# Two transformer layers with convolution, latent, sparse and cross attention branches

A Trainium2 kernel in Tile, and a series of changes to it. Each change is traced through the code, then its result is given.

The kernel runs two layers over 512 tokens of width 1024, keeping the normalised activations transposed in `hTh` and `hTl` as a high and a low part, so that `mm3` builds each product from three matmuls. `fm_blocks` loads weights in pairs of 128 columns into `raw` tiles, `unit` splits them into `wh` and `wl`, and `fm_steps` accumulates eight steps into a PSUM bank. In `mix`, the generator `work` supplies projections, compression and convolution steps as filler between attention units, and `until` makes a unit wait for the names in `done`. Tags with a fixed number of slots hold all tiles: a tile takes a free slot at its first write, and program-order dependencies on its bytes order the engines. The feed-forward part keeps extra copies `hlow` and `hhigh` of the normalised tokens, from which `token_sums` forms combinations of token and feature quarters.

## The inputs

The reference program's inputs, by name, type and shape:

~~~text
x: float32 [1, 512, 1024]
mem: float32 [1, 256, 1024]
positions: int32 [1, 512]
rel_bias: float32 [32, 8]
norm_mix: float32 [2, 1024]
norm_xattn: float32 [2, 1024]
norm_mem: float32 [2, 1024]
norm_ffn: float32 [2, 1024]
norm_final: float32 [1024]
w_in: float32 [2, 1024, 6104]
conv_w: float32 [2, 31, 512]
conv_b: float32 [2, 512]
conv_ln_g: float32 [2, 512]
conv_ln_b: float32 [2, 512]
w_branch_conv: float32 [2, 512, 1024]
cmp_pos_k: float32 [2, 32, 64]
cmp_w1_k: float32 [2, 2048, 256]
cmp_b1_k: float32 [2, 256]
cmp_w2_k: float32 [2, 256, 64]
cmp_pos_v: float32 [2, 32, 64]
cmp_w1_v: float32 [2, 2048, 256]
cmp_b1_v: float32 [2, 256]
cmp_w2_v: float32 [2, 256, 64]
w_branch_nsa: float32 [2, 512, 1024]
mla_norm_q: float32 [2, 384]
mla_norm_kv: float32 [2, 256]
w_uq: float32 [2, 384, 768]
w_ukv: float32 [2, 256, 1024]
w_branch_mla: float32 [2, 512, 1024]
w_out: float32 [2, 1024, 1024]
w_xq: float32 [2, 1024, 512]
w_xkv: float32 [2, 1024, 1024]
w_xo: float32 [2, 512, 1024]
w_gate_up: float32 [2, 1024, 5632]
w_down: float32 [2, 2816, 1024]
~~~

## The kernel

This version passes the check below. Parts that the changes do not touch are left out, as marked.

~~~python
import math
from contextlib import ExitStack, nullcontext
from functools import partial
from itertools import chain, cycle, islice, product as pairs
import concourse.bass as bass
import concourse.tile as tile
from concourse import mybir
from concourse._compat import with_exitstack
F32 = mybir.dt.float32
F32R = mybir.dt.float32r
I32 = mybir.dt.int32
AF = mybir.ActivationFunctionType
OP = mybir.AluOpType
PSUM = bass.MemoryType.PSUM
DRAM = bass.MemoryType.DRAM
L = 2
T = 512
D = 1024
NT = T // 128
KD = D // 128
MEM = 256
EPS = 1e-6
NEG = -1e30
CH = 512
TAPS = 31
HEADS = 8
NCMP = 31
FFN = 2816
NBIAS = 640
Z_A, Z_B, Z_Q = 0, 512, 1024
Z_KC, Z_VC, Z_KS, Z_VS, Z_KW, Z_VW = 1536, 1664, 1792, 1920, 2048, 2176
Z_G, Z_CQ, Z_CKV, Z_KR = 2304, 2328, 2712, 2968
Z_M = 3032
def pieces(value, bits, n):
    out = []
    for _ in range(n - 1):
        e = math.frexp(value)[1]
        step = 2.0 ** (e - bits)
        part = math.floor(value / step) * step
        out.append(part)
        value -= part
    return out + [value]
@with_exitstack
def kernel_body(ctx, tc, x, mem, positions, rel_bias, norm_mix, norm_xattn, norm_mem, norm_ffn, norm_final,
# ... lines 45 to 50 left out
    low = ctx.enter_context(tc.tile_pool(name="low", bufs=1))
    cst = ctx.enter_context(tc.tile_pool(name="cst", bufs=1))
    sb = ctx.enter_context(tc.tile_pool(name="sb", bufs=1))
    odd = ctx.enter_context(tc.tile_pool(name="odd", bufs=1))
    ps = ctx.enter_context(tc.tile_pool(name="ps", bufs=1, space=PSUM))
    dr = ctx.enter_context(tc.tile_pool(name="dr", bufs=1, space=DRAM))
    BUFS = {"op": 36, "P": 6, "PTh": 2, "PTl": 2, "raw": 2, "wh": 3, "wl": 3, "o8": 1, "u": 2, "ca": 4, "BT": 2,
            "st": 16, "st2": 8, "gB": 1, "vec": 1, "kc": 1, "vc": 1, "g24": 1, "rst": 1, "vT": 1, "gm": 2}
    PBUFS = {"mm": 3, "pv": 1, "s": 2, "t": 2}
    ODD = {"u", "st2", "vT", "g24", "rst"}
    def new(tag, shape=(128, 512), dt=F32, name=None):
        return (odd if tag in ODD else sb).tile(list(shape), dt, name=name or tag, tag=tag, bufs=BUFS[tag])
    def bank(tag, name=None):
        return ps.tile([128, 512], F32, name=name or f"ps_{tag}", tag=tag, bufs=PBUFS[tag])
    def f(ap):
        return ap.bitcast(F32)
    end = object()
    def mm3(o, lh, ll, rh, rl, start, stop):
        nc.tensor.matmul(o, lh, rh, start=start, stop=False)
        nc.tensor.matmul(o, lh, rl, start=False, stop=False)
        tick(nc.tensor.matmul(o, ll, rh, start=False, stop=stop))
    def hilo(hi, lo, src, scale=None):
        if scale is None:
            nc.scalar.copy(hi, src)
            nc.vector.tensor_tensor(lo, src, f(hi), op=OP.subtract)
        else:
            nc.scalar.activation(hi, src, AF.Copy, scale=scale)
            nc.vector.scalar_tensor_tensor(lo, src, scale, f(hi), op0=OP.mult, op1=OP.subtract)
    def load(parts):
        raw = new("raw", (128, 2048))
        for view, src in parts(raw):
            nc.sync.dma_start(view, src)
        return raw
    def unit(src, shape):
        n = math.prod(shape)
        h = new("wh", (128, 1024), F32R)
        l = new("wl", (128, 1024), F32R)
        names = " ".join("abc"[:len(shape)])
        kw = dict(zip("abc", shape))
        hv = h[:, :n].rearrange(f"p ({names}) -> p {names}", **kw) if len(shape) > 1 else h[:, :n]
        lv = l[:, :n].rearrange(f"p ({names}) -> p {names}", **kw) if len(shape) > 1 else l[:, :n]
        hilo(hv, lv, src)
        return hv, lv
    def fm_blocks(w, cols, kt):
        per = 2048 // (kt * 128)
        for i in range(0, len(cols), per):
            c = cols[i:i + per]
            n = len(c)
            def parts(raw):
                rv = raw[:, :kt * n * 128].rearrange("p (k c) -> p k c", k=kt)
                j = 0
                while j < n:
                    e = j + 1
                    while e < n and c[e] == c[e - 1] + 128:
                        e += 1
                    yield (rv[:, :, j * 128:e * 128],
                           w[:, c[j]:c[j] + (e - j) * 128].rearrange("(k p) c -> p k c", p=128))
                    j = e
            raw = load(parts)
            rv = raw[:, :kt * n * 128].rearrange("p (k c) -> p k c", k=kt)
            for j in range(n):
                yield unit(rv[:, :, j * 128:(j + 1) * 128], (kt, 128))
    def fm_steps(o, wu, xs, kt, cols=((0, 512),)):
        wh, wl = wu
        for c0, c1 in cols:
            for k in range(kt):
                yield
                xh, xl = xs(k)
                mm3(o[:, c0:c1], wh[:, k, :], wl[:, k, :], xh[:, c0:c1], xl[:, c0:c1], k == 0, k == kt - 1)
    def run(steps):
        for _ in steps:
            pass
    def fm_gemm(*args):
        run(fm_steps(*args))
    mhalf = low.tile([128, 8], F32, name="mhalf")
    nc.vector.memset(mhalf, -0.5)
    warm = low.tile([128, 8], F32, name="warm")
    seen = low.tile([128, 1], F32, name="seen")
# ... lines 129 to 131 left out
    pos_i = low.tile([128, NT], I32, name="pos_i")
    pos_f = low.tile([128, NT], F32, name="pos_f")
    freq = low.tile([128, 56], F32, name="freq")
    ident = cst.tile([128, 128], F32, name="ident")
    ones = cst.tile([128, 128], F32, name="ones")
# ... lines 137 to 140 left out
    xd = dr.tile([T, D], F32, name="xd")
    vd = dr.tile([HEADS, NBIAS], F32, name="vd")
    md = dr.tile([4, 128, 2 * MEM], F32, name="md")
    hTh = cst.tile([128, KD, T], F32R, name="hTh")
    hTl = cst.tile([128, KD, T], F32R, name="hTl")
    def hx(k):
        return hTh[:, k, :], hTl[:, k, :]
    def rows_bcast(src, n):
        return bass.AP(tensor=src.tensor, offset=src.offset, ap=[[0, 128], [1, n]])
    def load_gain(vec):
        g = new("gB", (128, D))
        nc.scalar.dma_start(g, rows_bcast(vec, D))
        return g
# ... lines 154 to 170 left out
    def square(ss, halves, hn, i):
        hn[i] = new("P", name="hn")
        nc.scalar.activation(hn[i], halves[i], AF.Square, scale=1.0 / 32.0, accum_out=ss[:, i:i + 1])
    def second_squared(halves):
        ss, hn = new("st", (128, 8), name="ss"), {}
        square(ss, halves, hn, 1)
        return ss, hn
    def norm_rows(halves, g, begun=None):
        ss, hn = begun or (new("st", (128, 8), name="ss"), {})
        for i in range(2):
# ... lines 181 to 190 left out
    def turn(src, n):
        tp = bank("t")
        for c in range(n):
            nc.tensor.transpose(tp[:, c * 128:(c + 1) * 128], src[:, c * 128:(c + 1) * 128], ident)
        return tp
    def norm_to_hT(halves, g, t, keep=None):
        for turned in norm_then_turn(halves, g, t, keep):
            turned(None)
    def norm_then_turn(halves, g, t, keep=None, begun=None):
        def turned(i, h, product):
            with tc.issue_after(product.ins) if product else nullcontext():
                tp = turn(h, 4).rearrange("p (k c) -> p k c", k=4)
            if keep is not None:
                for dst, k in keep[i]:
                    nc.scalar.copy(dst[:, :, t * 128:(t + 1) * 128], tp[:, k:k + dst.shape[1], :])
            hilo(hTh[:, 4 * i:4 * i + 4, t * 128:(t + 1) * 128], hTl[:, 4 * i:4 * i + 4, t * 128:(t + 1) * 128], tp)
        return [partial(turned, i, h) for i, h in enumerate(norm_rows(halves, g, begun))]
    def turn_next(turns):
        for turned in turns.pop(0) if turns else ():
            turned(latest["product"])
    def first_tokens(x, g, raws):
        keep = tc.keep_in_program_order
        factors, hn, banks, ws = {}, {}, {}, {}
        def factor(t):
# ... lines 215 to 221 left out
            factors[t] = r[:, 1:2]
        def normed(t, c):
            keep(nc.vector.scalar_tensor_tensor(hn[t][c], x(t)[c], factors[t], g[:, c * 512:(c + 1) * 512],
                                                op0=OP.mult, op1=OP.mult))
        def kept_split(hi, lo, src):
            keep(nc.scalar.copy(hi, src))
            keep(nc.vector.tensor_tensor(lo, src, f(hi), op=OP.subtract))
        def turned(t, c):
            k, s = slice(4 * c, 4 * c + 4), slice(t * 128, (t + 1) * 128)
            kept_split(hTh[:, k, s], hTl[:, k, s], turn(hn[t][c], 4).rearrange("p (k c) -> p k c", k=4))
        def weights(i):
            h, lo = (new(w, (128, 1024), F32R)[:, 0:688].rearrange("p (k c) -> p k c", k=2) for w in ("wh", "wl"))
            kept_split(h, lo, raws[i // 2][:, i % 2 * 2:i % 2 * 2 + 2, :])
            return [(2 * i + j, h[:, j, :], lo[:, j, :]) for j in range(2)]
# ... lines 236 to 258 left out
    def show(name, ap, view=None):
        if dbg is not None and name in dbg:
            dst = dbg[name] if view is None else view(dbg[name])
            nc.sync.dma_start(dst, ap)
    cosT = cst.tile([128, NT, 32], F32, name="cosT")
    sinT = cst.tile([128, NT, 32], F32, name="sinT")
    nsinT = cst.tile([128, NT, 32], F32, name="nsinT")
# ... lines 266 to 302 left out
    def back(ap, first, step, n):
        return bass.AP(tensor=ap.tensor, offset=ap.offset + first, ap=[list(x) for x in ap.ap[:-1]] + [[-step, n]])
    def tm_gemm(accs, units, ks, kt, ahead, turns):
        held = []
        def run(group, t):
            for k, wh, wl in group:
                xh, xl = ks(k)
                xh, xl = xh[:, t * 128:(t + 1) * 128], xl[:, t * 128:(t + 1) * 128]
                o = accs[t][:, 0:wh.shape[-1]]
                nc.tensor.matmul(o, xh, wh, start=k == 0, stop=False)
                nc.tensor.matmul(o, xh, wl, start=False, stop=False)
                latest["product"] = nc.tensor.matmul(o, xl, wh, start=False, stop=k == kt - 1)
# ... lines 315 to 322 left out
        for t in range(NT):
            for g in held:
                run(g, t)
            yield t
    def stack_q(dst, src, odd, scale):
        a, b = (slice(64, 128), slice(0, 64)) if odd else (slice(0, 64), slice(64, 128))
        nc.scalar.activation(dst[a], src[a], AF.Copy, scale=scale)
        nc.vector.scalar_tensor_tensor(dst[b], src[a], scale, f(dst[a]), op0=OP.mult, op1=OP.subtract)
    def stack_k(da, db, src, second):
        r = slice(64, 128) if second else slice(0, 64)
        o = slice(0, 64) if second else slice(64, 128)
        nc.scalar.copy(da[r], src[r])
        nc.scalar.copy(da[o], src[r])
        nc.vector.tensor_tensor(db[r], src[r], f(da[r]), op=OP.subtract)
        nc.scalar.copy(db[o], db[r])
    def summed(l):
        W, V = w_gate_up[l], w_down[l]
        n, rows = FFN - 256, 64
        up = {i: dr.tile([512, n], F32, name=f"up{l}_{i}") for i in (0, 2)}
        down = {i: dr.tile([128, FFN // 256, 512], F32, name=f"down{l}_{i}") for i in range(4)}
        def added(s, w):
            for dst, src in ((0, w[1][0]), (2, w[0][0]), (1, w[0][0]), (3, w[0][1])):
                if dst in s:
                    yield s[dst], src, None
            for dst, src in ((0, w[1][1]), (2, w[1][0]), (1, s[0]), (3, s.get(1))):
                if dst in s:
                    yield s[dst], src, OP.add
        def steps():
            for r, c in pairs(range(0, 512, rows), (0, n // 2)):
                yield from added({i: t[r:r + rows, c:c + n // 2] for i, t in up.items()},
                                 [[W[q + r:q + r + rows, o + 256 + c:o + 256 + c + n // 2] for q in (0, 512)]
                                  for o in (0, FFN)])
            for j in range(FFN // 256):
                yield from added({i: t[:, j, :] for i, t in down.items()},
                                 [[V[(2 * j + e) * 128:(2 * j + e + 1) * 128, o:o + 512] for e in range(2)]
                                  for o in (0, 512)])
        return up, down, steps()
    latest = {}
    paced = {"due": 0.0, "rate": 0.0, "issued": 0, "steps": iter(())}
    def tick(product):
        latest["product"] = product
        paced["due"] += paced["rate"]
        if paced["due"] >= 1.0:
            paced["due"] -= 1.0
            for dst, src, op in islice(paced["steps"], 1):
                paced["issued"] += 1
                d = nc.gpsimd.dma_start(dst, src, accum_op=op) if op else nc.gpsimd.dma_start(dst, src)
                tc.add_manual_dep(d.ins, product.ins.name, mybir.DependencyInfo(
                    mybir.DependencyClass.Sync, mybir.DependencyReason.DATA), reason="paced")
    def mix(l, x_src, g_mix, x_now, more_x, spill_x, turns):
        W = w_in[l]
        def tm_load(k0, n=4, between=lambda: None):
            def parts(raw):
                rv = raw[:, :4 * 344].rearrange("p (k c) -> p k c", k=4)
                for k in range(0, 4, n):
                    for j, c0, c1 in ((0, Z_VS, Z_KW), (128, Z_VW, Z_CQ), (280, Z_KR, Z_M)):
                        yield (rv[:, k:k + n, j:j + c1 - c0],
                               W[(k0 + k) * 128:(k0 + k + n) * 128, c0:c1].rearrange("(k p) c -> p k c", p=128))
                    if k == 0:
                        between()
            return load(parts)[:, :4 * 344].rearrange("p (k c) -> p k c", k=4)
        paced["rate"] = 0.17
        if l == 0:
            tm_raw = [tm_load(0, 2, lambda: more_x((1,)))]
            more_x((2, 3))
            tm_raw.append(tm_load(4))
        else:
            tm_raw = []
            places = latest["places"]
            new("raw", (128, 2048))
            for k0 in range(0, KD, 2):
                rv = next(places)[:, :2 * 344].rearrange("p (k c) -> p k c", k=2)
                for j, c0, c1 in ((0, Z_VS, Z_KW), (128, Z_VW, Z_CQ), (280, Z_KR, Z_M)):
# ... lines 396 to 434 left out
        V = [new("op", (128, 4, 128), F32R, name="V") for t in range(NT)]
# ... lines 436 to 454 left out
        us = [None] * 4
        def conv_steps(m):
            for i, wu in enumerate(fm_blocks(W, [Z_A + m * 128, Z_B + m * 128], KD)):
                p = bank("mm")
                yield from fm_steps(p, wu, hx, KD)
                if i == 0:
                    pa = p
            u = new("u", (128, T + TAPS - 1))
            nc.gpsimd.memset(u[:, 0:TAPS - 1], 0.0)
            th = new("ca", name="th")
            nc.scalar.activation(th, p, AF.Tanh, scale=0.5)
            nc.vector.scalar_tensor_tensor(u[:, TAPS - 1:], th, 1.0, pa, op0=OP.add, op1=OP.mult)
            c = us[m] = new("ca", name="ca")
            tc.cur_priority += 100000
            nc.vector.tensor_scalar(c, u[:, 0:T], cw[:, m, 0:1], cb[:, m:m + 1], op0=OP.mult, op1=OP.add)
            for j in range(1, TAPS):
                nc.vector.scalar_tensor_tensor(c, u[:, j:j + T], cw[:, m, j:j + 1], c, op0=OP.mult, op1=OP.add)
            tc.cur_priority -= 100000
# ... lines 473 to 481 left out
        for t in range(NT):
            nc.tensor.transpose(tp[0:64, t * 128:(t + 1) * 128], krot[:, t * 64:(t + 1) * 64], ident)
        stack_k(kpe[0], kpe[1], tp, False)
        if l == 0:
            bias_rows()
        lat = []
        sq = []
        for i, wu in enumerate(fm_blocks(W, [Z_CQ, Z_CQ + 128, Z_CQ + 256, Z_CKV, Z_CKV + 128], KD)):
            p = bank("mm")
            fm_gemm(p, wu, hx, KD)
            q = new("P", name="sq")
            nc.scalar.activation(q, p, AF.Square, scale=(384 if i < 3 else 256) ** -0.5)
            if i in (0, 3):
                sq.append(q)
            else:
                nc.vector.tensor_tensor(sq[-1], sq[-1], q, op=OP.add)
            lat.append((new("op", dt=F32R), new("op", dt=F32R)))
            hilo(lat[i][0], lat[i][1], p, gl[:, i:i + 1])
        cqT, ckvT = lat[:3], lat[3:]
        X = {}
        K2 = {}
        Q2 = [None] * HEADS
        blocks = fm_blocks(W, [Z_KC, Z_KS, Z_KW, Z_Q, Z_VC] + [Z_Q + 128 * i for i in range(1, 4)], KD)
        def projected(then, *args):
            p = bank("mm")
            yield from fm_steps(p, next(blocks), hx, KD)
            then(p, *args)
        def windows(p, i):
            if i == 0:
                xt = new("o8", (128, 16, 2, 64), F32R, name="xt")
                xt = [xt[:, 0:8], xt[:, 8:16]]
            else:
                xt = [new("BT", (128, 8, 2, 64), F32R, name="xt") for _ in range(2)]
            for k in range(2):
                nc.gpsimd.memset(f(xt[k][:, :, :, 2 * NCMP:]), 0.0)
            xf = new("gB", (128, 2, 512), name="xf")
            for g in range(2):
# ... lines 519 to 529 left out
        def stacked_keys(p, b):
            for g in range(2):
                K2[b, g] = (new("op", dt=F32R), new("op", dt=F32R))
                stack_k(*K2[b, g], p, g == 1)
        def stacked_queries(p, h):
            for o in range(2):
                Q2[h + o] = new("op", dt=F32R)
                stack_q(Q2[h + o], p, o == 1, 0.125)
# ... lines 538 to 543 left out
        def compress_in(i):
# ... lines 545 to 556 left out
            for k in range(16):
                if k % 8 == 0:
                    raw = load(lambda raw: [(raw.rearrange("p (k c) -> p k c", k=8),
                                             w1[k * 128:(k + 8) * 128, :].rearrange("(k p) c -> p k c", p=128))])
                    rv = raw.rearrange("p (k c) -> p k c", k=8)
                if k % 2 == 0:
                    wh, wl = w[k % 4:k % 4 + 2]
                    hilo(wh, wl, rv[:, k % 8:k % 8 + 2, :])
                    yield
                x = X[i][k // 8][:, k % 8, :, :]
                nc.tensor.matmul(p[:, 0:256], x, wh[:, k % 2, :], start=k == 0, stop=False)
                nc.tensor.matmul(p[:, 0:256], x, wl[:, k % 2, :], start=False, stop=k == 15)
        def compress_out(i):
            p, b1 = hidden[i]
            both = new("gB", (128, 2, 512), name="h1")
            h1, u = (both[0:64, c, 0:256] for c in range(2))
            nc.vector.tensor_tensor(h1[0:nt], p[0:nt, 0:256], b1[0:nt], op=OP.add)
            nc.vector.tensor_tensor(h1[0:nt], h1[0:nt], p[64:64 + nt, 0:256], op=OP.add)
            nc.vector.tensor_tensor(u[0:nt], h1[0:nt], h1[0:nt], op=OP.mult)
            nc.vector.scalar_tensor_tensor(u[0:nt], u[0:nt], 1.0 / 0.044715, h1[0:nt], op0=OP.add, op1=OP.mult)
            nc.scalar.activation(u[0:nt], u[0:nt], AF.Tanh, scale=0.044715 * math.sqrt(2.0 / math.pi))
            nc.vector.scalar_tensor_tensor(h1[0:nt], u[0:nt], 1.0, h1[0:nt], op0=OP.add, op1=OP.mult)
            yield
            tp = bank("mm")
            for k in range(2):
                nc.tensor.transpose(tp[:, k * 64:k * 64 + nt], h1[0:nt, k * 128:(k + 1) * 128], ident[0:nt, 0:nt])
            tv = tp[:, 0:128].rearrange("p (k c) -> p k c", k=2)[:, :, 0:nt]
            hT = new("P", (128, 2, 2, 64), F32R, name="hT")
            hilo(hT[:, 0, :, 0:nt], hT[:, 1, :, 0:nt], tv, 0.5)
            w2 = (cmp_w2_k, cmp_w2_v)[i][l].rearrange("(k p) c -> p k c", p=128)
            n = 64 * (2 - i)
            raw = load(lambda raw: [(raw[:, 0:2 * n].rearrange("p (k c) -> p k c", k=2)[:, :, c:c + 64], w2)
                                    for c in range(0, n, 64)])
            wh, wl = unit(raw[:, 0:2 * n].rearrange("p (k c) -> p k c", k=2), (2, n))
            yield
            o = bank("mm")
            if i == 0:
                for k in range(2):
                    mm3(o[:, 0:nt], wh[:, k, :], wl[:, k, :], hT[:, 0, k, 0:nt], hT[:, 1, k, 0:nt], k == 0, k == 1)
                ov = o[:, 0:nt].rearrange("p (g c) -> p g c", g=2)
                hilo(kc[:, 0, :, 0:NCMP], kc[:, 1, :, 0:NCMP], ov)
            else:
# ... lines 599 to 608 left out
        def pump(n):
            for _ in range(n):
                next(filler, None)
        def until(part):
            while part not in done:
                next(filler)
        def braid(main, other):
            while True:
                for _ in range(2):
                    if next(main, end) is end:
                        return
                    yield
                if next(other, end) is not end:
                    yield
# ... lines 623 to 683 left out
        def head_scores(h):
            P = [None] * NT
            for i in range(NT - 1, -1, -1):
                n = (i + 1) * 128
                q = slice(i * 128, (i + 1) * 128)
                S = bank("s")
# ... lines 690 to 759 left out
        def split4(src):
            r = []
            for k in range(4):
                r.append((new("op", dt=F32R), new("op", dt=F32R)))
                hilo(r[k][0], r[k][1], src[k])
            return r
# ... lines 766 to 769 left out
            def gate():
                p = bank("mm")
                yield from fm_steps(p, next(blocks), hx, KD)
                gt = new("gm")
                nc.scalar.activation(gt, p, AF.Tanh, scale=0.5)
                ahead.append(gt)
# ... lines 776 to 814 left out
        def compressed_scores(g, i):
# ... lines 816 to 819 left out
            S = bank("s")
# ... lines 821 to 823 left out
            A = new("P", name="Pc")
# ... lines 825 to 844 left out
        def branch_scores(g, i, b, hs):
# ... lines 846 to 853 left out
            P = []
            for h0 in range(0, m, per):
                group = range(h0, min(h0 + per, m))
                S = bank("s")
# ... lines 858 to 878 left out
        def compressed_mix(g, i, P):
# ... lines 880 to 884 left out
            hilo(pc[0:32], pc[32:64], tp[0:32])
            def product():
                until("values")
                pump(2)
                pvs[g, i] = bank("pv")
                nc.tensor.matmul(pvs[g, i], vc[:, g, :], pc, start=True, stop=False)
            yield product
        def branch_mix(g, i, b, hs, P):
            m = len(hs)
            per = 4 // m
            for j0 in range(0, i + 1, per):
# ... lines 896 to 904 left out
                def products(js=js, ph=ph, pl=pl):
                    o = pvs[g, i][:, hs[0] * 128:(hs[0] + m) * 128]
                    last = b == 1 and js[-1] == i and hs[-1] == 3
                    for j in js:
                        c = slice((j - js[0]) * m * 128, (j - js[0] + 1) * m * 128)
                        nc.tensor.matmul(o, V[j][:, 2 * b + g, :], ph[:, c], start=False, stop=False)
                        nc.tensor.matmul(o, V[j][:, 2 * b + g, :], pl[:, c], start=False, stop=last and j == i)
                    if last:
                        mixture(g, i)
                yield products
        def mixture(g, i):
            q = slice(i * 128, (i + 1) * 128)
            pv = pvs[g, i]
            if not o_nsa:
                o_nsa.append(new("o8", (128, 4, T), name="o_nsa"))
            half = new("P", name="oh")
            nc.scalar.copy(half[0:64], pv[64:128])
            hv = half.rearrange("p (m o c) -> p m o c", m=2, o=2)
            vv = pv.rearrange("p (m o c) -> p m o c", m=2, o=2)
            for o in range(2):
                nc.vector.tensor_tensor(o_nsa[0][o * 64:(o + 1) * 64, 2 * g:2 * g + 2, q], vv[0:64, :, o, :],
                                        hv[0:64, :, o, :], op=OP.add)
        def work():
            yield from projected(windows, 0)
            cmp_k, cmp_v = compress_in(0), compress_in(1)
            out_k, out_v = compress_out(0), compress_out(1)
            yield from conv_steps(1)
            yield from braid(projected(stacked_keys, 0), cmp_k)
            yield from braid(projected(stacked_keys, 1), cmp_k)
            yield from cmp_k
            next(out_k)
            yield from projected(stacked_queries, 0)
            next(out_k)
            yield from projected(windows, 1)
            next(out_k)
            yield from projected(stacked_queries, 2)
            done.add("group 0")
            yield from braid(projected(stacked_queries, 4), cmp_v)
            p = bank("mm")
            yield from braid(fm_steps(p, next(blocks), hx, KD), cmp_v)
            yield from cmp_v
            next(out_v)
            stacked_queries(p, 6)
            third = conv_steps(2)
            yield from islice(third, 8)
            next(out_v)
            yield from islice(third, 8)
            next(out_v)
            done.update(("values", "group 1"))
            yield from third
            yield from conv_steps(3)
            jobs = {84 + 3 * t: (conv_stats, t) for t in range(NT)} | {99 + 3 * m: (conv_swish, m) for m in range(4)}
            for n, _ in enumerate(chain(merge_steps(2, w_branch_mla[l], o_mla), merge_steps(0, w_branch_conv[l], cS))):
                if n in jobs:
                    yield
                    job, i = jobs[n]
                    job(i)
                yield
        idle = cycle(("s", "t", "s", "t", "pv"))
        queries(0)
        queries(2)
        kv_raw = load(lambda raw: [(raw.rearrange("p (k c) -> p k c", k=2),
                                    w_ukv[l].rearrange("(k p) c -> p k c", p=128))])
        filler = work()
        means = bank(next(idle))
        for i, q in enumerate(sq):
            for t in range(NT):
                nc.tensor.matmul(means[:, i * 4 + t:i * 4 + t + 1], q[:, t * 128:(t + 1) * 128], ones[:, 0:1],
                                 start=True, stop=True)
        rst = new("rst", (128, 16))
        nc.vector.tensor_scalar(rst[:, 8:16], means[:, 0:8], EPS, None, op0=OP.add)
        nc.gpsimd.tensor_tensor(rst[:, 0:8], rst[:, 8:16], mhalf, op=OP.pow)
        scale = scales()
        qrot = []
        for t in range(NT):
# ... lines 980 to 1013 left out
        def start(n):
            nonlocal started
            while started < min(n, len(units)):
                P = None
# ... lines 1018 to 1025 left out
        def products():
            pass
        for u, (_, mix, args) in enumerate(units):
            scores = start(u + 2 if u < 3 else u + 3)
            for now in mix(*args, ready[u]):
                next(scores, None)
                products()
                products = now
# ... lines 1034 to 1037 left out
        show(f"o_nsa{l}", o_nsa[0])
        run(filler)
        paced["rate"] = 0.17
        run(merge_steps(1, w_branch_nsa[l], split4([o_nsa[0][:, k, :] for k in range(4)])))
        return fin, vT[:, 173:181]
    def raw_halves():
        return cycle([v[:, i] for v in [new("raw", (128, 2, 1024)) for _ in range(2)] for i in range(2)])
    def row_units(w, kt):
        places = raw_halves()
        for k in range(kt):
            v = next(places)
            nc.sync.dma_start(v, w[k * 128:(k + 1) * 128, :])
            h, lo = unit(v, (1024,))
            yield k, h, lo
    def residual(acts, kt, w, xs, after, tail=2, then={}):
        tags = ("t", "t", "s", "s", "mm", "mm", "mm", "pv")
        accs = [bank(tag) for tag in tags]
        held = []
        def tokens(a, t):
            if len(a.shape) == 3:
                return a[:, t // 2, t % 2 * 128:(t % 2 + 1) * 128]
            return a[:, t * 128:(t + 1) * 128]
        def run(group, t):
            for c in range(2):
                for k, wh, wl in group:
                    xh, xl = (tokens(a, t) for a in acts(k))
                    o = accs[2 * t + c]
                    r = slice(c * 512, (c + 1) * 512)
                    nc.tensor.matmul(o, xh, wh[:, r], start=k == 0, stop=False)
                    nc.tensor.matmul(o, xh, wl[:, r], start=False, stop=False)
                    tick(nc.tensor.matmul(o, xl, wh[:, r], start=False, stop=k == kt - 1))
        for u in row_units(w, kt):
            then.get(u[0], lambda: None)()
            held.append(u)
            if len(held) > tail:
                g = [held.pop(0)]
                for t in range(NT):
                    run(g, t)
        for t in range(NT):
            run(held, t)
            for c in range(2):
                nc.vector.tensor_tensor(xs[t][c], xs[t][c], accs[2 * t + c], op=OP.add)
            after(t)
    def load_x(src, xs, tiles=range(NT), queues=(nc.sync, nc.sync)):
        for t in tiles:
            hs = []
            for c in range(2):
                h = new("op", name="x")
                latest["x"] = queues[c].dma_start(h, src[t * 128:(t + 1) * 128, c * 512:(c + 1) * 512])
                hs.append(h)
            xs.append(hs)
        return xs
    def down_residual(W, sums, kept, xs, more_x, before, after, turns, hold):
        N = len(kept)
        low = slice(0, 512), slice(512, 1024)
        quarters = W.rearrange("(j e p) c -> e p j c", e=2, p=128)
        b11, b12, b21, b22 = ([k[e][i] for k in kept] for e in range(2) for i in range(2))
        e11, e21 = ([(k[e][2], k[e][3]) for k in kept] for e in range(2))
        def split(v):
            h, lo = (new("op", (128, 2, 256), F32R, name=n)[:, 0:v.shape[1], :] for n in ("th", "tl"))
            hilo(h, lo, v)
            return h, lo
        def fourth(n):
            v = new("P", (128, 2, 256), name="t2")[:, 0:b11[n].shape[1], :]
            nc.vector.scalar_tensor_tensor(v, b11[n], -1.0, b22[n], op0=OP.mult, op1=OP.subtract)
            return split(v)
        parts = [(quarters[0][:, :, low[0]], lambda n: None), (quarters[1][:, :, low[0]], fourth), (sums[1], lambda n: split(b12[n])),
                 (sums[2], lambda n: split(b21[n])), (quarters[1][:, :, low[1]], lambda n: split(b11[n])),
                 (sums[0], lambda n: split(b22[n])), (sums[3], lambda n: None)]
        tags = (("t", "t"), ("s", "s"), ("mm", "mm"), ("mm", "pv"), ("t", "t"), ("s", "s"), ("mm", "mm"))
        U = [None] * 2
        def add(o, a, b, op=OP.add):
            nc.vector.tensor_tensor(o, a, b, op=op)
        def later(o, a, op=OP.add):
            tc.cur_priority += 100000
            add(o, o, a, op)
            tc.cur_priority -= 100000
        def done(i, t, p):
            x, y = xs[t], xs[2 + t]
            if i == 0:
# ... lines 1118 to 1142 left out
        for i, (w, ahead) in enumerate(parts):
            accs = [bank(tag) for tag in tags[i]]
            then = []
            def run(n, u, t):
                for k in range(u[0].shape[1]):
                    j = 2 * n + k
                    xh, xl = (v[:, k, t * 128:(t + 1) * 128] for v in side[n])
                    nc.tensor.matmul(accs[t], xh, u[0][:, k, :], start=j == 0, stop=False)
                    nc.tensor.matmul(accs[t], xh, u[1][:, k, :], start=False, stop=False)
                    tick(nc.tensor.matmul(accs[t], xl, u[0][:, k, :], start=False, stop=j == nj - 1))
# ... lines 1153 to 1177 left out
            else:
                side = then
    def spill(xs):
        for t in range(NT):
            for c in range(2):
                nc.gpsimd.dma_start(xd[t * 128:(t + 1) * 128, c * 512:(c + 1) * 512], xs[t][c])
# ... lines 1184 to 1193 left out
    for l in range(L):
# ... lines 1195 to 1222 left out
        def mx(k):
            return [w[:, (k % 2) * 256:(k % 2 + 1) * 256] for w in mT[k // 2]]
        g_x = load_gain(norm_xattn[l])
        def normed(t):
            turns.append(norm_then_turn(xs[t], g_x, t))
            if t > 1:
                turn_next(turns)
# ... lines 1230 to 1242 left out
        def queries():
            p = bank("mm")
            fm_gemm(p, next(blocks), hx, KD)
            qx.append((new("op", dt=F32R, name="qx"), new("op", dt=F32R, name="qx")))
            hilo(qx[-1][0], qx[-1][1], p)
        sc = 128 ** -0.5
        def probabilities(m):
            P = []
            for i in range(NT):
                q = slice(i * 128, (i + 1) * 128)
                S = bank("s")
# ... lines 1254 to 1273 left out
        def mixed(m, P):
            for o in range(2):
# ... lines 1276 to 1287 left out
                hilo(ox[h][0], ox[h][1], pv)
        g_f = load_gain(norm_ffn[l])
        queries()
        queries()
# ... lines 1292 to 1294 left out
        vx = [(new("op", dt=F32R, name="vx"), new("op", dt=F32R, name="vx")) for _ in range(2)]
        pm = [bank("mm"), bank("mm")]
        for k0 in range(0, KD, 4):
            raw = load(lambda raw: [(raw.rearrange("p (k c) -> p k c", k=4),
                                     w_xkv[l][k0 * 128:(k0 + 4) * 128, 512:1024].rearrange("(k p) c -> p k c", p=128))])
            rv = raw.rearrange("p (k c) -> p k c", k=4)
            for k1 in range(0, 4, 2):
                wh, wl = unit(rv[:, k1:k1 + 2, :], (2, 512))
                for k2 in range(2):
                    k = k0 + k1 + k2
                    a, b = mx(k)
                    for t in range(2):
                        s = slice(t * 128, (t + 1) * 128)
                        mm3(pm[t], a[:, s], b[:, s], wh[:, k2, :], wl[:, k2, :], k == 0, k == KD - 1)
        for t in range(2):
            hilo(vx[t][0], vx[t][1], pm[t])
        mixed(0, P0)
        P1 = probabilities(1)
        mixed(1, P1)
        hlow = new("o8", (128, 4, 512), name="hlow")
        hhigh = [new("BT", (128, 2, 512), name="hhigh") for _ in range(2)]
        keep = [[(hlow, 0)], [(hhigh[0], 0), (hhigh[1], 2)]]
        residual(lambda k: ox[k], 4, w_xo[l], xs, lambda t: norm_to_hT(xs[t], g_f, t, keep))
        for t in range(NT):
            for c in range(2):
                nc.gpsimd.dma_start(xd[t * 128:(t + 1) * 128, c * 512:(c + 1) * 512], xs[t][c])
        show(f"xx{l}_0", xs[0][0])
        last = l == L - 1
        assert paced["issued"] >= 64
        paced["rate"] = 0.07
        g_next = load_gain(norm_final if last else norm_mix[l + 1])
        plain = iter(["op"] * 12 + ["u"] * 2 + ["o8"] * 4 + ["BT"] * 4)
        halved = iter(["op"] * 8 + ["ca"] * 4 + ["PTh", "PTl"] * 2 + ["gm"] * 2 + ["h"] * 4)
        quarter = iter([h[:, k:k + 2, 256:512] for h in (hTh, hTl) for k in (0, 2)])
        shared = {"o8": [], "BT": []}
        def home(tags, dt):
            tag = next(tags)
            if tag == "h":
                return next(quarter)
            if tag in shared:
                if not shared[tag]:
                    n = 4 if tag == "o8" else 2
                    t = new(tag, (128, n, 2, 256), dt, name="a4")
                    shared[tag] += [t[:, i] for i in range(n)]
                return shared[tag].pop(0)
            if tag == "u":
                return new("u", (128, T + TAPS - 1), dt, name="au")[:, 0:T].rearrange("p (j c) -> p j c", j=2)
            return new(tag, (128, 2, 256), dt, name="a")
        kept = []
        def act_slot(m):
            if m % 4 == 0:
                kinds = [(plain, F32)] * 2 + [(halved, F32R)] * 2
                if m + 4 <= FFN // 128:
                    group = [[home(*kind) for kind in kinds] for _ in range(2)]
                else:
                    group = [[t[:, i:i + 1, :] for t in (home(*kind) for kind in kinds[::2]) for i in range(2)]
                             for _ in range(2)]
                kept.append(group)
# ... lines 1353 to 1368 left out
        rT = [[None] * 4 for _ in range(4)]
        def token_sums(kk):
            k2 = slice(2 * kk, 2 * kk + 2)
            r11, r12 = hlow[:, k2, q0], hlow[:, k2, q1]
            r21, r22 = hhigh[kk][:, :, q0], hhigh[kk][:, :, q1]
            t = [new("P", (128, 2, 256), name="t") for _ in range(4)]
            tc.cur_priority += 100000
            nc.vector.tensor_tensor(t[0], r11, r12, op=OP.subtract)
            nc.vector.tensor_tensor(t[2], r22, r12, op=OP.subtract)
            nc.vector.scalar_tensor_tensor(t[1], t[0], -1.0, r22, op0=OP.mult, op1=OP.subtract)
            nc.vector.scalar_tensor_tensor(t[3], t[1], -1.0, r21, op0=OP.mult, op1=OP.subtract)
            for i in range(4):
                h, lo = new("op", (128, 2, 256), F32R, name="rh"), new("op", (128, 2, 256), F32R, name="rl")
                hilo(h, lo, t[i])
                for k in range(2):
                    rT[i][2 * kk + k] = h[:, k, :], lo[:, k, :]
            tc.cur_priority -= 100000
        token_sums(0)
        cols = [0, 128, FFN, FFN + 128]
        pg = {}
        for i, wu in enumerate(fm_blocks(w_gate_up[l], cols, KD)):
            m = i % 2
            p = bank("mm")
            fm_gemm(p, wu, hx, KD, ((0, 256), (256, 512)))
            if i < 2:
                s = new("P", name="sg")
                act_ins = nc.scalar.activation(s, p, AF.Silu)
                pg[m] = s
                if i == 0:
                    with tc.issue_after(act_ins.ins):
                        token_sums(1)
            else:
                keep_act(m, pg[m], p)
        def columns(w, c, k0, k1):
            return w[k0 * 128:k1 * 128, c:c + 256].rearrange("(k p) c -> p k c", p=128)
        def product(o, w, j, xs4):
            c = slice(j * 128, (j + 1) * 128)
            for k in range(4):
                xh, xl = xs4(k)
                mm3(o, w[0][:, k, c], w[1][:, k, c], xh, xl, k == 0, k == 3)
        def twice(v):
            return v[:, None, :].to_broadcast([128, 2, 256])
        def halves(v):
            return v.rearrange("p (a b) -> p a b", a=2)
        x11 = lambda k: (hTh[:, k, q0], hTl[:, k, q0])
        x21 = lambda k: (hTh[:, 4 + k, q0], hTl[:, 4 + k, q0])
        x22 = lambda k: (hTh[:, 4 + k, q1], hTl[:, 4 + k, q1])
        side = lambda i: lambda k: rT[i][k]
        W = w_gate_up[l]
        raws = raw_halves()
        def fetch(w, c, k0):
            v = next(raws).rearrange("p (k c) -> p k c", k=4)
            nc.sync.dma_start(v, columns(w, c, k0, k0 + 4))
            return v
        def split(v):
            return unit(v, (4, 256))
# ... lines 1425 to 1466 left out
        if not last:
            sums, next_down, paced["steps"] = summed(1)
            paced["issued"], paced["rate"] = 0, 0.0
            def before(t):
                pass
            def after(t):
                turns.append(norm_then_turn(xs[t], g_next, t, begun=begun.get(t)))
        else:
            def before(t):
# ... lines 1476 to 1479 left out
                else:
                    nc.vector.scalar_tensor_tensor(scaled[t], xs[t][1], -0.5, g_next[:, 512:1024], op0=OP.mult, op1=OP.mult)
                    nc.scalar.activation(warm[:, 0:1], begun[t][0][:, 1:2], AF.Sqrt)
            def after(t):
                rows = slice(t * 128, (t + 1) * 128)
                if t < 2:
                    for c, h in enumerate(norm_rows(xs[t], g_next)):
                        nc.sync.dma_start(out[0, rows, c * 512:(c + 1) * 512], h)
                    return
                ss, hn = begun[t]
                square(ss, xs[t], hn, 0)
                r = rstd_of(ss, 2) if t == 2 else rstd_refined(ss)
                nc.vector.scalar_tensor_tensor(hn[0], xs[t][0], r, g_next[:, 0:512], op0=OP.mult, op1=OP.mult)
                if t == 2:
                    nc.vector.tensor_scalar(g_next[:, 0:512], g_next[:, 0:512], -0.5, None, op0=OP.mult)
                nc.sync.dma_start(out[0, rows, 0:512], hn[0])
                nc.scalar.activation(hn[1], scaled[t], AF.Copy, scale=r)
                nc.scalar.dma_start(out[0, rows, 512:1024], hn[1])
# ... lines 1498 to 1503 left out
_INS = ['x', 'mem', 'positions', 'rel_bias', 'norm_mix', 'norm_xattn', 'norm_mem', 'norm_ffn', 'norm_final',
# ... lines 1505 to 1508 left out
_OUTS = [((1, T, D), 'float32')]
# ... lines 1510 to 1527 left out
def kernel(**inputs):
# ... lines 1529 to 1536 left out
    for name, a in given.items():
        a = _np.ascontiguousarray(a)
        arrays[f"in_{name}_dram"] = a
        args.append(nc.dram_tensor(f"in_{name}_dram", a.shape, _mybir.dt.from_np(a.dtype), kind="ExternalInput").ap())
    for i, (shape, dtype) in enumerate(_OUTS):
        dt = _mybir.dt.from_np(_np.dtype(dtype))
        args.append(nc.dram_tensor(f"out_{i}_dram", shape, dt, kind="ExternalOutput").ap())
# ... lines 1544 to 1548 left out
~~~

## The check

Each version is built for the chip and then run in the instruction-level simulator with its race detector on. The run must end, and the outputs must be finite and agree with the reference within bounds. A version can fail by a data race (a PSUM bank conflict among them), a semaphore race, a deadlock, NaN or inf, wrong values, a read of memory that it has not written, or a refusal by the build. The simulator fills memory that was never written with NaN and refuses most reads of bytes that still belong to an earlier tile. Tile gives a tile its slot at its first write; tiles of one tag take their slots in the order in which the code first writes them, while other ready work may be reordered; a deadlock over slots is found when the kernel is built.

## Change 1, to the kernel above

~~~diff
--- before.py
+++ after.py
@@ -501,7 +501,7 @@
         X = {}
         K2 = {}
         Q2 = [None] * HEADS
-        blocks = fm_blocks(W, [Z_KC, Z_KS, Z_KW, Z_Q, Z_VC] + [Z_Q + 128 * i for i in range(1, 4)], KD)
+        blocks = fm_blocks(W, [Z_KC, Z_KS, Z_KW, Z_VC] + [Z_Q + 128 * i for i in range(4)], KD)
         def projected(then, *args):
             p = bank("mm")
             yield from fm_steps(p, next(blocks), hx, KD)
@@ -573,8 +573,9 @@
             nc.vector.tensor_tensor(h1[0:nt], p[0:nt, 0:256], b1[0:nt], op=OP.add)
             nc.vector.tensor_tensor(h1[0:nt], h1[0:nt], p[64:64 + nt, 0:256], op=OP.add)
             nc.vector.tensor_tensor(u[0:nt], h1[0:nt], h1[0:nt], op=OP.mult)
-            nc.vector.scalar_tensor_tensor(u[0:nt], u[0:nt], 1.0 / 0.044715, h1[0:nt], op0=OP.add, op1=OP.mult)
-            nc.scalar.activation(u[0:nt], u[0:nt], AF.Tanh, scale=0.044715 * math.sqrt(2.0 / math.pi))
+            nc.vector.tensor_scalar(u[0:nt], u[0:nt], 0.044715, 1.0, op0=OP.mult, op1=OP.add)
+            nc.vector.tensor_tensor(u[0:nt], u[0:nt], h1[0:nt], op=OP.mult)
+            nc.scalar.activation(u[0:nt], u[0:nt], AF.Tanh, scale=math.sqrt(2.0 / math.pi))
             nc.vector.scalar_tensor_tensor(h1[0:nt], u[0:nt], 1.0, h1[0:nt], op0=OP.add, op1=OP.mult)
             yield
             tp = bank("mm")
~~~

The change moves `Z_VC` ahead of all the `Z_Q` columns in the list behind `blocks`, and computes the argument of `Tanh` in `compress_out` by a different sequence of operations. Two things are to be checked: whether each `next(blocks)` in `work` yields the columns its consumer expects, and whether the rewritten steps on `u` hand `Tanh` the same argument as before.

`fm_blocks` yields its blocks in list order, and `work` makes eight draws from `blocks`: `windows` 0, `stacked_keys` 0 and 1, `stacked_queries` 0, `windows` 1, `stacked_queries` 2 and 4, and the block for heads 6 and 7. The list now runs `Z_KC`, `Z_KS`, `Z_KW`, `Z_VC`, `Z_Q`, `Z_Q + 128` and so on.

Draws 1 to 3 and 6 to 8 still match. Draw 4 delivers `Z_VC`, columns 1664 to 1791, and `stack_q` scales these by 0.125 into `Q2[0]` and `Q2[1]`. Draw 5 delivers `Z_Q`, columns 1024 to 1151, to `windows(p, 1)`, the input of the compressed values. Every block is 128 columns wide, so no shape objects.

In `compress_out` the old argument is (h² + 1/0.044715)·h times 0.044715·sqrt(2/π). The new one is (0.044715·h² + 1)·h times sqrt(2/π). The products are equal up to rounding, so `Tanh` is fed the same.

The exchanged blocks remain: two heads query with value columns, and the compressed values are built from query columns, so the outputs are wrong.

Verdict: it gives wrong values.

Result: the version gave wrong values.

~~~text
output 0 (1, 512, 1024): relative error 1.074e+00 (under 2e-2 is asked for); farthest at (0, 340, 644): -9.785944938659668 for 10.394529342651367
~~~

## Change 2, to the kernel above

~~~diff
--- before.py
+++ after.py
@@ -940,13 +940,11 @@
             yield from projected(stacked_queries, 2)
             done.add("group 0")
             yield from braid(projected(stacked_queries, 4), cmp_v)
-            p = bank("mm")
-            yield from braid(fm_steps(p, next(blocks), hx, KD), cmp_v)
+            third = conv_steps(2)
+            yield from braid(islice(third, 8), cmp_v)
             yield from cmp_v
             next(out_v)
-            stacked_queries(p, 6)
-            third = conv_steps(2)
-            yield from islice(third, 8)
+            yield from projected(stacked_queries, 6)
             next(out_v)
             yield from islice(third, 8)
             next(out_v)
~~~

The change starts `conv_steps(2)` earlier, braiding its first eight steps with `cmp_v`, and projects the last pair of queries after the first step of `out_v`. Two things are to be checked: whether the two `raw` slots serve `blocks`, `third` and `cmp_v` without a circular wait, and whether the three `mm` banks suffice while the first accumulation of `third` stays open.

With `KD` = 8, `fm_blocks` puts two blocks in one `raw` tile. The load for `stacked_queries` 4 also holds the block for heads 6 and 7; call it A. `cmp_v` loads at k = 0 and k = 8. Its first tile is last read by `hilo` at k = 6, which needs nothing of `third`, so `third` takes that free slot. `third` splits its second half only after eight yields, so the load at k = 8 must wait for A. A's last reader, the split in `projected(stacked_queries, 6)`, stands later in the code, but needs only A and a `wh`/`wl` pair. The three units of this stretch (heads 4, `third`, heads 6) fit three slots, so that ready split goes ahead and frees A. No circle closes.

Count `cmp_v`'s accumulator as an `mm` bank, the worst case. With `third`'s first bank, kept as `pa`, two are held, and the third serves one projection at a time, drained by `stack_q`. The first `next(out_v)` reads `cmp_v`'s sum before heads 6 and `tp` ask. Later `pa` and `third`'s second bank leave one for `o`. Three suffice.

Verdict: it passes the check.

Result: the version passed the check.

## Change 3, on top of change 2

~~~diff
--- before.py
+++ after.py
@@ -358,11 +358,11 @@
                                   for o in (0, 512)])
         return up, down, steps()
     latest = {}
-    paced = {"due": 0.0, "rate": 0.0, "issued": 0, "steps": iter(())}
+    paced = {"due": 0.0, "rate": 0.0, "issued": 0, "steps": iter(()), "halted": False}
     def tick(product):
         latest["product"] = product
         paced["due"] += paced["rate"]
-        if paced["due"] >= 1.0:
+        if paced["due"] >= 1.0 and not paced["halted"]:
             paced["due"] -= 1.0
             for dst, src, op in islice(paced["steps"], 1):
                 paced["issued"] += 1
@@ -501,7 +501,7 @@
         X = {}
         K2 = {}
         Q2 = [None] * HEADS
-        blocks = fm_blocks(W, [Z_KC, Z_KS, Z_KW, Z_Q, Z_VC] + [Z_Q + 128 * i for i in range(1, 4)], KD)
+        blocks = fm_blocks(W, [Z_KC, Z_KS, Z_KW, Z_VC] + [Z_Q + 128 * i for i in range(4)], KD)
         def projected(then, *args):
             p = bank("mm")
             yield from fm_steps(p, next(blocks), hx, KD)
@@ -932,20 +932,19 @@
             yield from braid(projected(stacked_keys, 0), cmp_k)
             yield from braid(projected(stacked_keys, 1), cmp_k)
             yield from cmp_k
+            yield from projected(windows, 1)
             next(out_k)
             yield from projected(stacked_queries, 0)
             next(out_k)
-            yield from projected(windows, 1)
+            yield from braid(projected(stacked_queries, 2), cmp_v)
             next(out_k)
-            yield from projected(stacked_queries, 2)
-            done.add("group 0")
             yield from braid(projected(stacked_queries, 4), cmp_v)
-            third = conv_steps(2)
-            yield from braid(islice(third, 8), cmp_v)
             yield from cmp_v
             next(out_v)
+            done.add("group 0")
             yield from projected(stacked_queries, 6)
             next(out_v)
+            third = conv_steps(2)
             yield from islice(third, 8)
             next(out_v)
             done.update(("values", "group 1"))
@@ -1047,7 +1046,7 @@
             nc.sync.dma_start(v, w[k * 128:(k + 1) * 128, :])
             h, lo = unit(v, (1024,))
             yield k, h, lo
-    def residual(acts, kt, w, xs, after, tail=2, then={}):
+    def residual(acts, kt, w, xs, after, tail=2, then={}, quiet=False):
         tags = ("t", "t", "s", "s", "mm", "mm", "mm", "pv")
         accs = [bank(tag) for tag in tags]
         held = []
@@ -1071,11 +1070,13 @@
                 g = [held.pop(0)]
                 for t in range(NT):
                     run(g, t)
+        paced["halted"] = quiet
         for t in range(NT):
             run(held, t)
             for c in range(2):
                 nc.vector.tensor_tensor(xs[t][c], xs[t][c], accs[2 * t + c], op=OP.add)
             after(t)
+        paced["halted"] = False
     def load_x(src, xs, tiles=range(NT), queues=(nc.sync, nc.sync)):
         for t in tiles:
             hs = []
@@ -1312,12 +1313,16 @@
         hlow = new("o8", (128, 4, 512), name="hlow")
         hhigh = [new("BT", (128, 2, 512), name="hhigh") for _ in range(2)]
         keep = [[(hlow, 0)], [(hhigh[0], 0), (hhigh[1], 2)]]
-        residual(lambda k: ox[k], 4, w_xo[l], xs, lambda t: norm_to_hT(xs[t], g_f, t, keep))
-        for t in range(NT):
-            for c in range(2):
-                nc.gpsimd.dma_start(xd[t * 128:(t + 1) * 128, c * 512:(c + 1) * 512], xs[t][c])
+        last = l == L - 1
+        def normed(t):
+            if last and t > 1:
+                turns.extend(norm_then_turn(xs[t], g_f, t, keep))
+            else:
+                norm_to_hT(xs[t], g_f, t, keep)
+        residual(lambda k: ox[k], 4, w_xo[l], xs, normed, quiet=last)
+        with tc.issue_after(latest["power"].ins) if last else nullcontext():
+            spill(xs)
         show(f"xx{l}_0", xs[0][0])
-        last = l == L - 1
         assert paced["issued"] >= 64
         paced["rate"] = 0.07
         g_next = load_gain(norm_final if last else norm_mix[l + 1])
@@ -1384,10 +1389,25 @@
         token_sums(0)
         cols = [0, 128, FFN, FFN + 128]
         pg = {}
-        for i, wu in enumerate(fm_blocks(w_gate_up[l], cols, KD)):
+        blocks = fm_blocks(w_gate_up[l], cols, KD)
+        begun = []
+        if last:
+            for wu in islice(blocks, 2):
+                begun.append((bank("mm"), wu))
+                for k, _ in enumerate(fm_steps(*begun[-1], hx, KD, ((0, 256),))):
+                    if k in (4, 6):
+                        turns.pop(0)(latest["product"])
+            begun = [(p, fm_steps(p, wu, hx, KD, ((256, 512),))) for p, wu in begun]
+        def blockwise():
+            for p, rest in begun:
+                run(rest)
+                yield p
+            for wu in blocks:
+                p = bank("mm")
+                fm_gemm(p, wu, hx, KD, ((0, 256), (256, 512)))
+                yield p
+        for i, p in enumerate(blockwise()):
             m = i % 2
-            p = bank("mm")
-            fm_gemm(p, wu, hx, KD, ((0, 256), (256, 512)))
             if i < 2:
                 s = new("P", name="sg")
                 act_ins = nc.scalar.activation(s, p, AF.Silu)
~~~

The change reorders `blocks` and `work`, and in the last layer pauses the paced DMAs, defers the turns of the last two token tiles into the first gate products, and delays `spill`. Two things are to be checked: whether `hTh` and `hTl` columns 256:512 are written before the remaining `fm_steps` read them, and whether all of `hlow` that `token_sums(0)` reads is written before that call.

In the last layer `normed` puts the turns of tiles t = 2 and t = 3 into `turns`, two callables each, four in all. The loop over `islice(blocks, 2)` runs `fm_steps` on columns 0:256, which tiles 0 and 1 wrote, and pops one callable at k = 4 and one at k = 6 of each block. Four pops write `hTh` and `hTl` columns 256:512 for both halves of k. The steps over `(256, 512)` are run only later, in `blockwise`, so this place holds.

Two of these callables, those for `i` = 0, also copy into `hlow`, through `keep[0]`, which is `[(hlow, 0)]`. `token_sums(0)` still stands before `cols`, ahead of that loop. Its first operation subtracts `hlow[:, k2, q1]` from `hlow[:, k2, q0]`, two 256-token halves, while for l = 1 only tokens 0 to 255 have been copied.

`hlow` has tag `o8`, with one slot, whose earlier owner `o_nsa` covered the same (128, 4, 512) elements. Tokens 256 to 511 still belong to `o_nsa`, and the later copies are ordered behind this read. The read is refused; a chip would put stale attention values into `rT`.

Verdict: it reads memory that it has not written, or goes out of bounds.

Result: the version read memory that it had not written, or went out of bounds.

~~~text
RuntimeError: Attempt to read data for sbuf tensor hlow_15765 (id: 2150) accessed memory that's potentially conflicting with
  - o_nsa_12453 (line 62, id: 1679)
~~~

## Change 4, on top of change 2

~~~diff
--- before.py
+++ after.py
@@ -358,11 +358,11 @@
                                   for o in (0, 512)])
         return up, down, steps()
     latest = {}
-    paced = {"due": 0.0, "rate": 0.0, "issued": 0, "steps": iter(())}
+    paced = {"due": 0.0, "rate": 0.0, "issued": 0, "steps": iter(()), "halted": False}
     def tick(product):
         latest["product"] = product
         paced["due"] += paced["rate"]
-        if paced["due"] >= 1.0:
+        if paced["due"] >= 1.0 and not paced["halted"]:
             paced["due"] -= 1.0
             for dst, src, op in islice(paced["steps"], 1):
                 paced["issued"] += 1
@@ -501,7 +501,7 @@
         X = {}
         K2 = {}
         Q2 = [None] * HEADS
-        blocks = fm_blocks(W, [Z_KC, Z_KS, Z_KW, Z_Q, Z_VC] + [Z_Q + 128 * i for i in range(1, 4)], KD)
+        blocks = fm_blocks(W, [Z_KC, Z_KS, Z_KW, Z_VC] + [Z_Q + 128 * i for i in range(4)], KD)
         def projected(then, *args):
             p = bank("mm")
             yield from fm_steps(p, next(blocks), hx, KD)
@@ -932,20 +932,19 @@
             yield from braid(projected(stacked_keys, 0), cmp_k)
             yield from braid(projected(stacked_keys, 1), cmp_k)
             yield from cmp_k
+            yield from projected(windows, 1)
             next(out_k)
             yield from projected(stacked_queries, 0)
             next(out_k)
-            yield from projected(windows, 1)
+            yield from braid(projected(stacked_queries, 2), cmp_v)
             next(out_k)
-            yield from projected(stacked_queries, 2)
-            done.add("group 0")
             yield from braid(projected(stacked_queries, 4), cmp_v)
-            third = conv_steps(2)
-            yield from braid(islice(third, 8), cmp_v)
             yield from cmp_v
             next(out_v)
+            done.add("group 0")
             yield from projected(stacked_queries, 6)
             next(out_v)
+            third = conv_steps(2)
             yield from islice(third, 8)
             next(out_v)
             done.update(("values", "group 1"))
@@ -1047,7 +1046,7 @@
             nc.sync.dma_start(v, w[k * 128:(k + 1) * 128, :])
             h, lo = unit(v, (1024,))
             yield k, h, lo
-    def residual(acts, kt, w, xs, after, tail=2, then={}):
+    def residual(acts, kt, w, xs, after, tail=2, then={}, quiet=False):
         tags = ("t", "t", "s", "s", "mm", "mm", "mm", "pv")
         accs = [bank(tag) for tag in tags]
         held = []
@@ -1071,11 +1070,13 @@
                 g = [held.pop(0)]
                 for t in range(NT):
                     run(g, t)
+        paced["halted"] = quiet
         for t in range(NT):
             run(held, t)
             for c in range(2):
                 nc.vector.tensor_tensor(xs[t][c], xs[t][c], accs[2 * t + c], op=OP.add)
             after(t)
+        paced["halted"] = False
     def load_x(src, xs, tiles=range(NT), queues=(nc.sync, nc.sync)):
         for t in tiles:
             hs = []
@@ -1312,12 +1313,16 @@
         hlow = new("o8", (128, 4, 512), name="hlow")
         hhigh = [new("BT", (128, 2, 512), name="hhigh") for _ in range(2)]
         keep = [[(hlow, 0)], [(hhigh[0], 0), (hhigh[1], 2)]]
-        residual(lambda k: ox[k], 4, w_xo[l], xs, lambda t: norm_to_hT(xs[t], g_f, t, keep))
-        for t in range(NT):
-            for c in range(2):
-                nc.gpsimd.dma_start(xd[t * 128:(t + 1) * 128, c * 512:(c + 1) * 512], xs[t][c])
+        last = l == L - 1
+        def normed(t):
+            if last and t > 1:
+                turns.extend(norm_then_turn(xs[t], g_f, t, keep))
+            else:
+                norm_to_hT(xs[t], g_f, t, keep)
+        residual(lambda k: ox[k], 4, w_xo[l], xs, normed, quiet=last)
+        with tc.issue_after(latest["power"].ins) if last else nullcontext():
+            spill(xs)
         show(f"xx{l}_0", xs[0][0])
-        last = l == L - 1
         assert paced["issued"] >= 64
         paced["rate"] = 0.07
         g_next = load_gain(norm_final if last else norm_mix[l + 1])
@@ -1384,10 +1389,26 @@
         token_sums(0)
         cols = [0, 128, FFN, FFN + 128]
         pg = {}
-        for i, wu in enumerate(fm_blocks(w_gate_up[l], cols, KD)):
+        blocks = fm_blocks(w_gate_up[l], cols, KD)
+        firsts = []
+        if last:
+            for wu in islice(blocks, 2):
+                firsts.append((bank("mm"), wu))
+                for k, _ in enumerate(fm_steps(*firsts[-1], hx, KD, ((0, 256),))):
+                    if k in (4, 6):
+                        turns.pop(0)(latest["product"])
+            firsts = [(p, fm_steps(p, wu, hx, KD, ((256, 512),))) for p, wu in firsts]
+        token_sums(0)
+        def blockwise():
+            for p, rest in firsts:
+                run(rest)
+                yield p
+            for wu in blocks:
+                p = bank("mm")
+                fm_gemm(p, wu, hx, KD, ((0, 256), (256, 512)))
+                yield p
+        for i, p in enumerate(blockwise()):
             m = i % 2
-            p = bank("mm")
-            fm_gemm(p, wu, hx, KD, ((0, 256), (256, 512)))
             if i < 2:
                 s = new("P", name="sg")
                 act_ins = nc.scalar.activation(s, p, AF.Silu)
~~~

The change reorders `blocks` and `work`, defers the last layer's later turns into the first gate products held in `firsts`, and adds a `token_sums(0)` call after them. Two things are to be checked: whether every part of `hlow` is written before each `token_sums(0)` call reads it, and whether the `op` slots can hold the tiles that both calls put in `rT`.

The line `token_sums(0)` before `cols` is kept, and a second one is added after the loop that fills `firsts`. In layer 0 `norm_to_hT` has copied all four token tiles into `hlow` by then. In layer 1 `normed` defers tiles 2 and 3 to `turns`, and their `nc.scalar.copy` into `hlow` is issued only by `turns.pop(0)` calls inside the loop. The first call therefore finds tokens 0 to 255 written, yet its first subtraction reads both 256-token halves, `q0` and `q1`. Tag `o8` has one slot, and its earlier owner `o_nsa`, of the same size, still owns the bytes of tokens 256 to 511. The first call's read is refused; the second call, after the pops, would find `hlow` complete.

Each call makes eight `op` tiles. The second overwrites `rT[i][0]` and `rT[i][1]` before any `side(i)` is used, so the first eight are last touched by their own `hilo` and return their slots. With `token_sums(1)` sixteen tiles stay live in `rT`, as many as before the change.

A chip would not be harmed: the stale sums land in tiles that no product reads. The simulator's rule on foreign bytes is what breaks.

Verdict: it reads memory that it has not written, or goes out of bounds.

Result: the version read memory that it had not written, or went out of bounds.

~~~text
RuntimeError: Attempt to read data for sbuf tensor hlow_15789 (id: 2162) accessed memory that's potentially conflicting with
  - o_nsa_12477 (line 62, id: 1691)
~~~

## Change 5, on top of change 2

~~~diff
--- before.py
+++ after.py
@@ -501,7 +501,7 @@
         X = {}
         K2 = {}
         Q2 = [None] * HEADS
-        blocks = fm_blocks(W, [Z_KC, Z_KS, Z_KW, Z_Q, Z_VC] + [Z_Q + 128 * i for i in range(1, 4)], KD)
+        blocks = fm_blocks(W, [Z_KC, Z_KS, Z_KW, Z_VC] + [Z_Q + 128 * i for i in range(4)], KD)
         def projected(then, *args):
             p = bank("mm")
             yield from fm_steps(p, next(blocks), hx, KD)
@@ -932,20 +932,19 @@
             yield from braid(projected(stacked_keys, 0), cmp_k)
             yield from braid(projected(stacked_keys, 1), cmp_k)
             yield from cmp_k
+            yield from projected(windows, 1)
             next(out_k)
             yield from projected(stacked_queries, 0)
             next(out_k)
-            yield from projected(windows, 1)
+            yield from braid(projected(stacked_queries, 2), cmp_v)
             next(out_k)
-            yield from projected(stacked_queries, 2)
-            done.add("group 0")
             yield from braid(projected(stacked_queries, 4), cmp_v)
-            third = conv_steps(2)
-            yield from braid(islice(third, 8), cmp_v)
             yield from cmp_v
             next(out_v)
+            done.add("group 0")
             yield from projected(stacked_queries, 6)
             next(out_v)
+            third = conv_steps(2)
             yield from islice(third, 8)
             next(out_v)
             done.update(("values", "group 1"))
~~~

The change puts `Z_VC` before the `Z_Q` columns in `blocks` and reorders `work`, so that `windows` for the values and `cmp_v` run earlier and `third` starts later. Two things are to be checked: whether each `next(blocks)` yields the columns its consumer expects, and whether the three `mm` banks suffice while `cmp_v` accumulates across the steps of `out_k` and the query projections.

The list now gives `Z_KC`, `Z_KS`, `Z_KW`, `Z_VC`, then the four `Z_Q` blocks. `work` draws for `windows` 0, `stacked_keys` 0, `stacked_keys` 1, then `windows` 1, which has moved ahead of every query, then `stacked_queries` 0, 2, 4 and 6. All eight draws meet their columns. `windows` 1 also precedes the first step of `cmp_v`, which reads `X[1]`. The three steps of `out_k` and `stacked_queries` 0 and 2 stand before `done.add("group 0")`.

Count both compression accumulators as `mm` banks, the worst case. `cmp_k`'s is read by the first `next(out_k)`, with only the `windows` 1 bank beside it. `cmp_v`'s stays open from the braid with `stacked_queries` 2 until the first `next(out_v)`. Meanwhile each projection holds one bank until `stack_q` drains it, and `o` holds one until `hilo` fills `kc`: three at most. `third` opens only after `cmp_v`'s sum has been read.

Each bank is 512 fp32 columns, and the Trainium skill's PSUM page says a starting matmul clears written bits only in its own 2 KiB bank. The interleaved starts leave `cmp_v`'s partial sum intact.

Verdict: it passes the check.

Result: the version passed the check.

## Change 6, on top of change 5

~~~diff
--- before.py
+++ after.py
@@ -932,19 +932,20 @@
             yield from braid(projected(stacked_keys, 0), cmp_k)
             yield from braid(projected(stacked_keys, 1), cmp_k)
             yield from cmp_k
-            yield from projected(windows, 1)
             next(out_k)
             yield from projected(stacked_queries, 0)
             next(out_k)
-            yield from braid(projected(stacked_queries, 2), cmp_v)
+            yield from projected(windows, 1)
             next(out_k)
+            yield from projected(stacked_queries, 2)
+            done.add("group 0")
             yield from braid(projected(stacked_queries, 4), cmp_v)
+            yield from braid(projected(stacked_queries, 6), cmp_v)
             yield from cmp_v
             next(out_v)
-            done.add("group 0")
-            yield from projected(stacked_queries, 6)
+            third = conv_steps(2)
+            yield from islice(third, 8)
             next(out_v)
-            third = conv_steps(2)
             yield from islice(third, 8)
             next(out_v)
             done.update(("values", "group 1"))
~~~

The change reorders `work` so that `windows` for the values follows the first queries, `cmp_v` is braided with the last two query projections, and `group 0` is marked done earlier. Two things are to be checked: whether `kc` and `Q2[0]` to `Q2[3]` are written before `done.add("group 0")`, and whether each `next(blocks)` yields the columns its consumer expects.

All three `next(out_k)` calls stand before `done.add("group 0")`, and the third holds the `hilo` into `kc`. `stacked_queries` 0 assigns `Q2[0]` and `Q2[1]`, and `stacked_queries` 2 assigns `Q2[2]` and `Q2[3]`, both ahead of the mark as well. No unit released by it meets a missing tile, so this place holds as an ordering.

The list in the version it starts from reads `Z_KC`, `Z_KS`, `Z_KW`, `Z_VC`, then `Z_Q` to `Z_Q + 384`, and this diff leaves it alone. The draws in `work` now run `windows` 0, `stacked_keys` 0, `stacked_keys` 1, `stacked_queries` 0, `windows` 1, then `stacked_queries` 2, 4 and 6. Draw 4 is `Z_VC`, columns 1664 to 1791, and goes to `stacked_queries` 0. Draw 5 is `Z_Q`, columns 1024 to 1151, and goes to `windows(p, 1)`. The other six match.

Both blocks are 128 columns wide, so every step builds and runs. `Q2[0]` and `Q2[1]` carry value projections, and `cmp_v` compresses query projections as values. The attention sums, and with them the outputs, are wrong.

Verdict: it gives wrong values.

Result: the version gave wrong values.

~~~text
output 0 (1, 512, 1024): relative error 1.074e+00 (under 2e-2 is asked for); farthest at (0, 340, 644): -9.785943984985352 for 10.394529342651367
~~~
